# Transformer layer: retention, sparse attention, squared-ReLU MLP and gated embedding merge

A Trainium2 kernel in Tile, and a series of changes to it. Each change is traced through the code, then its result is given.

The kernel computes one layer in fp32 by splitting the operands of its dense products into a rounded `hi` and a residual `lo` of type F32R and issuing three matmuls per product in `mm3`. Most weight pieces are loaded into three `raw` slots; ScalarE makes `hi`, VectorE or GpSimd makes `lo`, and each `Item` names the parts its matmuls need and how many parts are to be split ahead. The MLP forms each 2x2 block product from seven products: `Up` pairs square the clipped sums into `T["ht"]`, and `Down` pairs add the result to `T["x1"]`, using PSUM banks `d`, `v`, `t` and `s`. After the matmuls of an item its post evacuates the bank, and `defer` moves follow-up work behind later items. Tracked reads and writes of each tile order the engines, and a tile whose tag has no free slot waits for an earlier tile's last access.

## The kernel

This version passes the check below. Parts that the changes do not touch are left out, as marked.

~~~python
from contextlib import ExitStack
import numpy as np
import concourse.bass as bass
import concourse.tile as tile
from concourse import mybir
F32 = mybir.dt.float32
F32R = mybir.dt.float32r
I32 = mybir.dt.int32
AF = mybir.ActivationFunctionType
ALU = mybir.AluOpType
AX = mybir.AxisListType
PSUM = bass.MemoryType.PSUM
P = 128
S = 512
D = 1024
KT = D // P
NH = 8
NQ = 4
EPS = 1e-6
NEG = -1e30
GELU_C = 0.7978845608028654
MAGIC = 1.5 * 2.0**23
MAGIC_HI = 1.5 * 2.0**33
# ... lines 24 to 26 left out
HALF_SHUFFLE = [(j + 16) % 32 for j in range(32)]
C_ID, C_CADD, C_C01 = 0, 128, 256
C_INVR, C_SGNR, C_INVN, C_SGNN = 288, 289, 291, 292
C_COLS = 294
G_MIX, G_MLP, G_PLE, G_GN = 0, 8, 16, 24
class Piece:
    def __init__(self, src, n=1024, width=512, keep=None, mark=0):
        self.src, self.n, self.width = src, n, width
        self.keep, self.mark = keep, mark
        self.raw, self.hi, self.lo = None, {}, {}
        self.other = ()
        self.first = None
    def load(self, sp):
        if isinstance(self.src, list):
            for i, x in enumerate(self.src):
                w = self.n // len(self.src)
                sp.dma_start(self.raw[:, i * w : (i + 1) * w], x)
        else:
            sp.dma_start(self.raw, self.src)
    def parts(self, c0=0, c1=None):
        return [(self, i) for i in range(c0 // self.width, -(-(c1 or self.n) // self.width))] if self.width else [(self, 0)]
    def cols(self, c0, c1):
        i = c0 // self.width
        c = slice(c0 - i * self.width, c1 - i * self.width)
        return self.hi[i][:, c], self.lo[i][:, c]
class Item:
    def __init__(self, cost, pe=None, post=None, parts=(), look=None, apart=False, eager=False):
        self.cost, self.pe, self.post, self.parts = cost, pe, post, tuple(parts)
        self.apart = apart
        self.eager = eager
        self.look = (4 - len(self.parts) if self.parts else 0) if look is None else look
def weave(a, b):
    ta, tb = sum(i.cost for i in a) or 1, sum(i.cost for i in b) or 1
    out, ca, cb = [], 0.0, 0.0
    a, b = list(a), list(b)
    while a or b:
        if not b or (a and ca / ta <= cb / tb):
            ca += a[0].cost
            out.append(a.pop(0))
        else:
            cb += b[0].cost
            out.append(b.pop(0))
    return out
class Op:
    def __init__(self, eng, cost, fn, deps=(), prio=0.0, take=(), give=()):
        self.eng, self.cost, self.fn, self.deps, self.prio = eng, cost, fn, [d for d in deps if d], prio
        self.take, self.give = tuple(take), tuple(give)
        self.end = None
# ... lines 75 to 110 left out
def layer_kernel(tc: tile.TileContext, a: dict, out: bass.AP):
    with ExitStack() as ctx:
        _layer_kernel(ctx, tc, a, out)
def _layer_kernel(ctx, tc, a, out):
# ... lines 115 to 118 left out
    P_ = {}
    def open_(name, **kw):
        g = tc.tile_pool(name=name, reuse_waits="tile", **kw)
        P_[name] = g.__enter__()
        open_pools[name] = g
        return P_[name]
    def close(*names):
        for n in names:
            open_pools.pop(n).__exit__(None, None, None)
# ... lines 128 to 132 left out
    def bank(tag, shape=(P, S)):
        return psp.tile(list(shape), F32, tag=tag, name="ps_" + tag, bufs={"s": 2, "t": 2}.get(tag, 1))
    psp.tile([P, 2 * S], F32, tag="s", name="ps_s", bufs=2)
# ... lines 136 to 138 left out
    def issue(p):
        if p.keep:
            if p.raw is None:
                p.raw = P_[p.keep].tile([P, p.n], F32, name=f"raw_{p.keep}_{p.mark}")
                p.load(sp)
        elif p.raw is None:
            assert pieces_[issued[0]] is p
            issued[0] += 1
            p.raw = wp.tile([P, p.n], F32, tag="raw", name="raw", bufs=3)
            p.load(sp)
    def split(n, low=True, eng=dve):
        split_part(*order[n], low, eng)
    def part_tile(p, i, c, tag):
        if p.keep:
            return P_[p.keep].tile([P, c.stop - c.start], F32R, name=f"{tag}_{p.keep}_{p.mark}_{i}")
        if p.first is not None and (p.first + i) % 6 > 3:
            return P_["ew"].tile([P, c.stop - c.start], F32R, tag=tag, name=tag, bufs=2)
        return wp.tile([P, c.stop - c.start], F32R, tag=tag, name=tag, bufs=4)
    def split_part(p, i, low=True, eng=dve):
        if not p.width and p.keep:
            return
        issue(p)
        if not p.width:
            return
        c = slice(i * p.width, min((i + 1) * p.width, p.n))
        if i not in p.hi:
            p.hi[i] = part_tile(p, i, c, "hi")
            act.activation(p.hi[i], p.raw[:, c], AF.Copy)
        if low and i not in p.lo:
            p.lo[i] = part_tile(p, i, c, "lo")
            eng.tensor_tensor(p.lo[i], p.raw[:, c], p.hi[i].bitcast(F32), op=ALU.subtract)
            if c.stop == p.n and not p.keep:
                used(p)
    def used(p):
        done.add(p)
        while issued[0] < len(pieces_) and (issued[0] < 3 or pieces_[issued[0] - 3] in done):
            issue(pieces_[issued[0]])
    def defer(fn):
        deferred.append(fn)
    def run(items):
        for it in items:
            order.extend(it.parts)
        for p, _ in order:
# ... lines 182 to 184 left out
        for it in items:
# ... lines 186 to 204 left out
            if it.post and not it.eager:
                it.post()
    def mm3(ps, sh, sl, mh, ml, first, last, again=False):
        pe.matmul(ps, sh, mh, start=first, stop=False, skip_group_check=again)
        pe.matmul(ps, sh, ml, start=False, stop=False, skip_group_check=again)
        pe.matmul(ps, sl, mh, start=False, stop=last, skip_group_check=again)
    def dense(tag, pieces, xs, post, nsub=2, off=0):
# ... lines 212 to 215 left out
        for part in np.array_split(np.arange(nk), nsub):
            mine = [mats[i] for i in part]
            new = []
            for p, c, _ in mine:
                for q in p.parts(c, c + P):
                    if q not in seen:
                        seen.add(q)
                        new.append(q)
            def go(mine=mine):
                if "ps" not in st:
                    st["ps"] = bank(tag)
# ... lines 227 to 232 left out
    def rsqrt(v, n, tag, eng=dve):
        yi = sm.tile([P, n], I32, tag=tag + "y", name="rs_y")
        q = sm.tile([P, n], F32, tag=tag + "q", name="rs_q")
        r = sm.tile([P, n], F32, tag=tag + "r", name="rs_r")
# ... lines 237 to 253 left out
    def parts(pool_, t, tag, name, late=False, **kw):
        hi = pool_.tile(list(t.shape), F32R, tag=tag + "h", name=name + "h", **kw)
        lo = pool_.tile(list(t.shape), F32R, tag=tag + "l", name=name + "l", **kw)
        act.activation(hi, t, AF.Copy)
        low = lambda: dve.tensor_tensor(lo, t, hi.bitcast(F32), op=ALU.subtract)
        if late:
            defer(low)
        else:
            low()
        return hi, lo
    T = {"blk": {}}
    cst = const.tile([P, C_COLS], F32, name="cst")
    gains = const.tile([P, 40], F32, name="gains")
    ident = cst[:, C_ID : C_ID + P]
    ident_r = const.tile([P, P], F32R, name="ident_r")
    mask_r = const.tile([P, 256], F32R, name="mask_r")
    ones = const.tile([P, 2], F32, name="ones")
    half_pi = const.tile([P, 1], F32, name="half_pi")
    gate = const.tile([P, NQ, 48], F32, name="gate")
    pp_dram = dram.tile([P, NQ, D], F32, name="pp_dram")
    wb, sums = {}, {}
    for name in ("w_mlp_up", "w_mlp_down"):
        wb[name] = a[name].rearrange("(q i) k (j c) -> i j q k c", i=2, j=2)
        sums[name] = {x: dram.tile([16, P, S], F32, name=f"{x}_{name}") for x in ("s1", "s2", "s3", "s4")}
# ... lines 278 to 287 left out
    def token_rstd(accs, tag, where="t"):
        def sums():
            ps = bank(where)
            for t in range(NQ):
                for i, acc in enumerate(accs):
                    pe.matmul(ps[:, 2 * t : 2 * t + 2], T[acc][:, t * P : (t + 1) * P], ones[:, 0:2], start=i == 0, stop=i == len(accs) - 1)
            T["ss"] = ps
        def after():
            v = sm.tile([P, NQ], F32, tag=tag + "v", name="v")
            dve.tensor_scalar(v, T["ss"][:, 0 : 2 * NQ].rearrange("p (t o) -> p t o", o=2)[:, :, 0], 1.0 / D, EPS, op0=ALU.mult, op1=ALU.add)
            T[tag] = rsqrt(v, NQ, tag)
        return Item(0.3, sums, after)
    def over_partitions(tag, dst, where="t"):
        def go():
            T["bc"] = bank(where)
            for t in range(NQ):
                pe.matmul(T["bc"][:, t * P : (t + 1) * P], T[tag][:, t : t + 1].broadcast_to([P, P]), ident, start=True, stop=True)
        return Item(0.9, go, lambda: act.activation(dst(), T["bc"], AF.Copy))
    items = []
    add = items.append
    def tables():
        H = S // 2
        def angles():
            ang, kk, kh = T["tb"] = [*(P_["n1"].tile([P, S], F32, name=f"tb{i}") for i in range(2)), P_["nx"].tile([P, S], F32, tag="nr1", name="tb2")]
# ... lines 312 to 316 left out
        def turns_():
            ang, kk, kh = T["tb"]
            dve.tensor_scalar_add(kh, kk, MAGIC_HI)
            dve.tensor_scalar_add(kh, kh, -MAGIC_HI)
            dve.tensor_tensor(kk, kk, kh, op=ALU.subtract)
# ... lines 322 to 329 left out
        def ends(n, name, cs, o):
# ... lines 331 to 338 left out
            if (name, o) == ("r", 1):
                act.activation(sm.tile([P, 1], F32, tag="tanh", name="tanh"), half_pi, AF.Tanh)
        return [Item(0, None, f) for f in (angles, turns_, lambda: folded(0), lambda: folded(1), *(lambda x=x, o=o: ends(*x, o) for x in ((0, "n", C_SGNN), (1, "r", C_SGNR)) for o in range(2)))]
    def load_positions(t):
        for i in range(2):
            sp.dma_start(t[64 * i : 64 * i + 64], a["positions"][:, i * (S // 2) : (i + 1) * (S // 2)].broadcast_to([64, S // 2]))
    table_items = tables()
    w_pp = [Piece(a["w_ple_proj"][i]) for i in range(2)]
    NV = 304
    w_nv = [Piece(a["w_nvg"][:, 3 * c : min(3 * c + 3, KT), :].rearrange("p k n -> p (k n)"), NV * min(3, KT - 3 * c), NV) for c in range(3)]
    def start():
        open_("oret", bufs=1)
        T["o_ret"] = P_["oret"].tile([P, KT, S], F32, name="o_ret")
        open_("kv", bufs=1)
        kv = P_["kv"]
        T["kc1"] = [kv.tile([P, 32 + 2 * S], F32R, name=f"kc1_{g}") for g in range(2)]
        T["kc2"] = [kv.tile([P, 32 + 2 * S], F32R, name=f"kc2_{g}") for g in range(2)]
        T["vcat"] = kv.tile([P, 2, 2, NQ, 128], F32R, name="vcat")
        T["vcmp"] = kv.tile([P, 2, 128], F32R, name="vcmp")
        hp = open_("h", bufs=1, side="right")
        T["h"] = [(hp.tile([P, S], F32R, name=f"h_hi{k}"), hp.tile([P, S], F32R, name=f"h_lo{k}")) for k in range(KT)]
        nx = open_("nx", bufs=1, side="right")
        T["cos_n"] = nx.tile([P, S], F32, name="cos_n")
        T["sin_n"] = nx.tile([P, S], F32, name="sin_n")
        ap = open_("a0", bufs=1, side="right")
        pT = ap.tile([P, 2, S], F32, name="pT")
        xT = T["xT"] = ap.tile([P, KT, S], F32, name="xT")
# ... lines 366 to 374 left out
        T["pos_i"] = nx.tile([P, S], I32, tag="nr2", name="pos_i")[:, 0 : S // 2]
# ... lines 376 to 382 left out
        T["acc"] = ap.tile([P, S], F32, name="acc")
        T["rb"] = ap.tile([P, S], F32, name="rb")
        for k in range(4):
            square_x(k)
        T["acc_b"] = ap.tile([P, S], F32, name="acc_b")
        pool.tensor_tensor(T["acc_b"], xT[:, KT - 2, :], xT[:, KT - 2, :], op=ALU.mult)
    def square_x(k):
        sq = T["acc"] if k == 0 else P_["a0"].tile([P, S], F32, tag="sq", name="sq", bufs=2)
        act.activation(sq, T["xT"][:, k, :], AF.Square)
        if k:
            dve.tensor_tensor(T["acc"], T["acc"], sq, op=ALU.add)
    add(Item(0, start))
    for nh in range(2):
        for t in range(NQ):
            def go(nh=nh, t=t):
                w = w_pp[nh]
                T["pp"] = bank("dvss"[t])
# ... lines 400 to 402 left out
            def post(nh=nh, t=t):
# ... lines 404 to 408 left out
                sb = P_["a0"].tile([P, S], F32, tag="pps", name="pp_sb", bufs=8)
# ... lines 410 to 421 left out
    def make_h(k):
        if k < KT:
            t = T["ht", k] = P_["a0"].tile([P, S], F32, tag="ht", name="ht", bufs=3)
# ... lines 425 to 430 left out
    def round_consts():
        act.activation(ident_r, ident, AF.Copy)
        act.activation(mask_r, T["mask"], AF.Copy)
    def rope_nsa(ps, scale=1.0, add=True):
        t1 = P_["nx"].tile([P, S], F32, tag="nr1", name="nr1")
        t2 = P_["nx"].tile([P, S], F32, tag="nr2", name="nr2")
# ... lines 437 to 452 left out
    for k in range(KT):
        add(Item(0, None, lambda k=k: make_h(k + 2) if k + 2 <= KT else None))
        def go(k=k):
            if k == 0:
                T["nv"] = [bank(x, (P, NV)) for x in ("d", "v", "s", "s")]
# ... lines 458 to 462 left out
    def cmp_start():
        n1 = open_("n1", bufs=1)
        T["dup"] = [n1.tile([P, 2, S], F32, name=f"dup{i}") for i in range(2)]
        T["pes"] = n1.tile([P, 2, 16], F32, name="pes")
        T["w2"] = n1.tile([P, 2, 2, 128], F32, name="w2")
        sp.dma_start(T["pes"], a["cmp_pe"])
        sp.dma_start(T["w2"], a["cmp_w2"])
        T["mask"] = n1.tile([P, 256], F32, tag="gl1", name="mask")
# ... lines 471 to 477 left out
    def load_cmp(i, c):
        p = w_cmp[i][c]
        p.raw = T["o_ret"][:, 2 * c : 2 * c + 2, :].rearrange("p a b -> p (a b)")
        sp.dma_start(p.raw, p.src)
    def blocks(i, groups=(0, 1)):
        if 0 in groups:
            T["blk"][i] = P_["n1"].tile([P, 16, 64], F32, tag="blk", name="blk")
# ... lines 485 to 493 left out
    def post_vc(ps):
        for g in range(2):
            r_ = slice(64 * g, 64 * g + 64)
            act.activation(T["dup"][1][0:64, g, :], ps[r_], AF.Copy)
            act.activation(T["dup"][1][64:128, g, 0 : S - 1], ps[r_, 1:], AF.Copy)
    def post_kc(ps):
        t1 = rope_nsa(ps)
        defer(lambda: take_kc(t1))
    def take_kc(t1):
        for g in range(2):
            r_ = slice(64 * g, 64 * g + 64)
            act.activation(T["dup"][0][0:64, g, :], t1[r_], AF.Copy)
            act.activation(T["dup"][0][64:128, g, 0 : S - 1], t1[r_, 1:], AF.Copy)
    def post_key(br):
        def post(ps):
            t1 = rope_nsa(ps, 0.125)
            defer(lambda: take(t1))
# ... lines 511 to 526 left out
    def compress(i):
# ... lines 528 to 530 left out
        for c2 in range(2):
            def go(c2=c2):
                if c2 == 0:
                    st["pc"] = bank("st"[i])
# ... lines 535 to 539 left out
            def post(c2=c2):
# ... lines 541 to 546 left out
                pc = st["pcs"] = n1.tile([64, 256], F32, tag="pcs", name="pcs")
# ... lines 548 to 550 left out
                sq = st["sq"] = n1.tile([64, 256], F32, tag="gl1", name="gl1")
# ... lines 552 to 555 left out
        def gelu():
            sq = st["sq"]
            gl = st["gl"] = P_["n1"].tile([64, 256], F32, tag="gl2", name="gl2")
# ... lines 559 to 561 left out
        def turn():
            st["pt"] = bank("st"[i], (P, 2, 64))
            for k in range(2):
                pe.transpose(st["pt"][:, k, 0:62], st["gl"][0:62, k * P : (k + 1) * P], ident[0:62, 0:62])
        def turned():
            st["ht"] = P_["n1"].tile([P, 2, 64], F32, tag="ht", name="ht")
            dve.tensor_copy(st["ht"][:, :, 0:62], st["pt"][:, :, 0:62])
# ... lines 569 to 597 left out
    def ret_start():
        open_("rt", bufs=1, side="right")
        rw = open_("rw", bufs=1, side="right")
        T["cos_r"] = rw.tile([P, S], F32, name="cos_r")
        T["sin_r"] = rw.tile([P, S], F32, name="sin_r")
    R = [dict() for _ in range(NH)]
    def rope_ret(h, which):
        def post(ps):
            rw = P_["rw"]
            t1 = rw.tile([P, S], F32, tag="t1", name="rope1")
            t2 = rw.tile([P, S], F32, tag="t2", name="rope2")
# ... lines 609 to 615 left out
    def head_dense(h):
        its = []
        def dec():
            R[h]["sil"] = P_["rw"].tile([P, 2, S], F32, tag="sil", name="sil", bufs=2)
        its.append(Item(0, dec))
        for e in range(2):
            def post_g(ps, e=e):
                th = P_["rw"].tile([P, S], F32, tag="t3", name="th")
                act.activation(th, ps, AF.Tanh, scale=0.5)
                defer(lambda: dve.scalar_tensor_tensor(R[h]["sil"][:, e, :], th, 1.0, ps, op0=ALU.add, op1=ALU.mult))
            its += dense("dv"[e], [Piece(a["w_ret_qkg"][h, 2 + e])], hs, post_g)
        wv = [Piece(a["w_ret_v"][h, c]) for c in range(2)]
        def post_v():
            vh = P_["rw"].tile([P, NQ, 256], F32R, tag="vh", name="vh")
            vl = P_["rw"].tile([P, NQ, 256], F32R, tag="vl", name="vl")
# ... lines 631 to 633 left out
            def low():
                for i in range(2):
                    o2 = slice(2 * i, 2 * i + 2)
                    dve.tensor_tensor(vl[:, o2, :], R[h]["pv"][i], vh[:, o2, :].bitcast(F32), op=ALU.subtract)
            defer(low)
        for k2 in range(4):
            def go(k2=k2):
                if k2 == 0:
                    R[h]["pv"] = [bank("d", (P, 2, 256)), bank("v", (P, 2, 256))]
                if k2 == 2:
                    R[h]["dec"] = P_["rw"].tile([P, S], F32, tag="dec", name="dec")
# ... lines 645 to 654 left out
    def head_core(h):
# ... lines 656 to 658 left out
        def inner(m2):
            def go():
                r["pi"] = [bank("t"), bank("t")]
                for i in range(2):
# ... lines 663 to 666 left out
            def post():
                for i in range(2):
                    mb = 2 * m2 + i
                    n = S - mb * P
                    t = P_["rw"].tile([P, S], F32, tag="t4", name="inn", bufs=2)
# ... lines 672 to 674 left out
        its += [inner(0), inner(1)]
        def go():
            po = r["po"] = bank("s", (P, NQ, 256))
            vh, vl = r["v"]
# ... lines 679 to 683 left out
        def post():
            po = r["po"]
            mv = sm.tile([P, NQ, 2], F32, tag="mv", name="mv")
            bs = sm.tile([P, NQ, 6], F32, tag="bs", name="bs")
# ... lines 688 to 691 left out
            ve = sm.tile([P, NQ], F32, tag="ve", name="ve")
            dve.tensor_scalar_add(ve, mv[:, :, 1], EPS)
            rs = rsqrt(ve, NQ, "gn")
            on = r["on"] = P_["rw"].tile([P, NQ, 256], F32, tag="on", name="on")
            def normed():
                for nb in range(NQ):
                    dve.tensor_scalar(on[:, nb, :], po[:, nb, :], mv[:, nb, 0:1], rs[:, nb : nb + 1], op0=ALU.subtract, op1=ALU.mult)
# ... lines 699 to 705 left out
        def gated():
            r["ret"] = []
            for e in range(2):
                t = P_["rw"].tile([P, S], F32, tag="t4", name="gated", bufs=2)
                g = G_GN + 2 * h + e
                dve.scalar_tensor_tensor(t, r["pt"][:, e, :], gains[:, g : g + 1], r["sil"][:, e, :], op0=ALU.mult, op1=ALU.mult)
                hi = P_["rt"].tile([P, S], F32R, tag=f"rth{h % 2}{e}", name="rth")
                lo = P_["rt"].tile([P, S], F32R, tag=f"rtl{h % 2}{e}", name="rtl")
# ... lines 714 to 755 left out
    copies2, adds2 = sum_steps(chunks[8:])
    def among(its, steps):
        o, n = [], 0
        for i, it in enumerate(its):
            o.append(it)
            while n < len(steps) * (i + 1) // len(its):
                o.append(Item(0, None, steps[n]))
                n += 1
        return o
# ... lines 765 to 772 left out
    def q_rope(quad, pr, ps):
        st = {}
        def turn():
            st["t"], st["t2"] = rope_nsa(ps(), add=False)
        def both():
            pool.tensor_tensor(st["t"], st["t"], st["t2"], op=ALU.add)
        def hi():
            if pr == 0:
                q_cat[quad] = P_["q"].tile([P, 4, S], F32R, tag="q", name="qcat")
# ... lines 782 to 802 left out
    def att_start():
        close("rt")
        nf = open_("nf", bufs=1, side="right")
        T["nsa"] = [nf.tile([P, 2, S], F32, name=f"nsa{i}") for i in range(4)]
        open_("th", bufs=3, side="right")
        open_("aw", bufs=1, side="right")
        T["pch"] = P_["aw"].tile([P, S], F32R, name="pch")
        act.activation(T["pch"][64:128], T["h"][0][0][64:128].bitcast(F32), AF.Copy, scale=0.0)
    add(Item(0, att_start))
    class Unit:
# ... lines 813 to 822 left out
        def begin(self):
            aw = P_["aw"]
            self.sc = aw.tile([P, 4, 32], F32, tag="sc", name="sc", bufs=4)
            self.nm = aw.tile([P, 4, 2], F32, tag="nm", name="nm", bufs=4)
            self.su = aw.tile([P, 4, 3], F32, tag="su", name="su", bufs=4)
            self.pr = aw.tile([P, 4, 2, self.nk], F32, tag=f"pr{self.qt}", name="pr")
# ... lines 829 to 848 left out
        def seen(self, j):
            return self.s[j][:, self.base : self.base + 256 * (self.qt + 1)].rearrange("p (b r j) -> p r b j", r=2, j=P)
# ... lines 851 to 866 left out
        def cmp_shift(self):
            cm = P_["aw"].tile([P, 4], F32, tag="cm", name="cm", bufs=2)
            dve.tensor_reduce(cm, self.sc, axis=AX.X, op=ALU.max)
            dve.tensor_tensor(self.sc, self.sc, cm.unsqueeze(2).broadcast_to([P, 4, 32]), op=ALU.subtract)
        def cmp_exp(self):
            act.activation(self.sc, self.sc, AF.Exp)
        def ratios(self):
            sc, su = self.sc, self.su
            dve.tensor_reduce(su[:, :, 0], sc, axis=AX.X, op=ALU.add)
            rr = self.rr = P_["aw"].tile([P, 4, 3], F32, tag="rr", name="rr", bufs=4)
            dve.reciprocal(rr, su)
        def gated(self):
# ... lines 879 to 883 left out
            pool.tensor_tensor(sc, sc, rr[:, :, 0:1].broadcast_to([P, 4, 32]), op=ALU.mult)
        def scale(self, i):
            kb, br = self.blocks[i]
            p = self.pr[:, :, br, kb * P : (kb + 1) * P]
            pool.tensor_tensor(p, p, self.rr[:, :, 1 + br : 2 + br].broadcast_to([P, 4, P]), op=ALU.mult)
        def turn_c(self):
            self.ptc = bank("t")
            for j in range(4):
                pe.transpose(self.ptc[0:32, j * P : (j + 1) * P], self.sc[:, j, :], ident)
        def high_c(self):
            act.activation(T["pch"][0:32], self.ptc[0:32], AF.Copy)
        def low_c(self):
            dve.tensor_tensor(T["pch"][32:64], self.ptc[0:32], T["pch"][0:32].bitcast(F32), op=ALU.subtract)
        def out_c(self):
            self.po = bank("v")
            pe.matmul(self.po, T["vcmp"][:, self.g, :], T["pch"], start=True, stop=False)
# ... lines 900 to 904 left out
        def high(self, i):
            hi = P_["aw"].tile([P, S], F32R, tag="pth", name="pth", bufs=2)
            act.activation(hi, self.t[i], AF.Copy)
            self.pt[i] = [hi]
        def low(self, i):
            lo = P_["aw"].tile([P, S], F32R, tag="ptl", name="ptl", bufs=2)
            dve.tensor_tensor(lo, self.t[i], self.pt[i][0].bitcast(F32), op=ALU.subtract)
            self.pt[i].append(lo)
# ... lines 913 to 918 left out
        def take_low(self):
            self.ol = P_["aw"].tile([64, S], F32, tag="ol", name="ol")
            act.activation(self.ol, self.po[64:128], AF.Copy)
# ... lines 922 to 929 left out
            def op(*x, **kw):
                out.append(Op(*x, prio=index, **kw))
                return out[-1]
# ... lines 933 to 965 left out
        def op(*x, prio=prio, **kw):
            out.append(Op(*x, prio=prio, **kw))
            return out[-1]
# ... lines 969 to 981 left out
    def gate_ret(n, prio):
        o = lambda: T["o_ret"][:, n, :]
        def post(op, ps, last, first):
            th = op("act", 0.48, lambda: act.activation(ps(), ps(), AF.Tanh, scale=0.5), [last])
            op("dve", 0.66, lambda: dve.scalar_tensor_tensor(o(), ps(), 1.0, o(), op0=ALU.add, op1=ALU.mult), [th], give=[("d", first)])
        return fill_ops(Piece(a["w_merge_gate"][n]), prio, post)
    th = {}
    def gate_nsa(n, prio):
        def tanh(ps):
            th[n] = P_["th"].tile([P, S], F32, tag="th", name="th")
            act.activation(th[n], ps(), AF.Tanh, scale=0.5)
        def post(op, ps, last, first):
            op("act", 0.48, lambda: tanh(ps), [last], give=[("d", first)])
        return fill_ops(Piece(a["w_merge_gate"][8 + n]), prio, post)
    q_done = {0: [], 1: [], 2: [], 3: []}
    q_taken = {}
    def q_fill(i, prio):
        quad, pr = i // 2, i % 2
        def post(op, ps, last, first):
            rope, both, hi, lo = q_rope(quad, pr, ps)
            r = op("dve", 2.0, rope, [last], take=["nr"], give=[("d", first)])
# ... lines 1003 to 1047 left out
    BANKS = ("d", "v", "t", "t", "s", "s")
    turn_ = [2]
    def next_bank():
        turn_[0] += 1
        return BANKS[turn_[0] % len(BANKS)]
    add(Item(0, merge_start))
    def nsa_parts(quad):
        for p in range(2):
            T["nsa_p"].append(parts(P_["np"], T["nsa"][quad][:, p, :], f"n{quad}{p}", "np"))
    def gate_items(n):
        def post(ps):
            th[n] = P_["mw"].tile([P, S], F32, tag="th", name="th", bufs=3 + 2)
            act.activation(th[n], ps, AF.Tanh, scale=0.5)
        return dense(next_bank(), [Piece(a["w_merge_gate"][8 + n])], hs, post)
    def merge_items(n):
        def post_m(ps):
            t = P_["mw"].tile([P, S], F32, tag="t", name="mt")
            dve.scalar_tensor_tensor(t, th[n], 1.0, ps, op0=ALU.add, op1=ALU.mult)
            dve.tensor_tensor(t, t, T["o_ret"][:, n, :], op=ALU.add)
            hi = P_["mp"].tile([P, S], F32R, name=f"m_hi{n}")
            lo = P_["mp"].tile([P, S], F32R, name=f"m_lo{n}")
# ... lines 1069 to 1078 left out
    def out_start():
        close("mw", "np", "th", "nf", "nx", "h")
        xp = open_("xp", bufs=1, side="right")
        T["x1"] = [xp.tile([P, S], F32, name=f"x1_{n}") for n in range(KT)]
        T["rb2"] = xp.tile([P, S], F32, name="rb2")
        T["gt"] = {}
        for k in range(KT // 2):
            for i in range(4):
                T["gt"][i, k] = [xp.tile([P, S], F32R, tag=f"gt{x}{i}{k}", name="gt") for x in "hl"]
# ... lines 1088 to 1091 left out
    SEVEN = ("x00", "x10", "x11", "t1", "t2", "t3", "t4")
    def seventh(x, k, of="gt"):
        i = SEVEN.index(x)
        hi, lo = T[of][i // 2, k]
        c = slice(i % 2 * (S // 2), i % 2 * (S // 2) + S // 2)
        return hi[:, c], lo[:, c]
    def taken(x, k, v, sign=1.0, of="gt"):
        hi, lo = seventh(x, k, of)
        act.activation(hi, v, AF.Copy, scale=sign)
        if sign == 1.0:
            defer(lambda: dve.tensor_tensor(lo, v, hi.bitcast(F32), op=ALU.subtract))
        else:
            defer(lambda: dve.scalar_tensor_tensor(lo, v, sign, hi.bitcast(F32), op0=ALU.mult, op1=ALU.subtract))
    def combined(n, g):
        x = T["x1"][n]
        H = S // 2
        k = n % 4
        if n < 4:
            t = T["gf32"][k] = P_["gp"].tile([P, S], F32, name=f"gf{k}")
            act.activation(t, x, AF.Copy, scale=gains[:, g + n : g + n + 1])
            taken("x00", k, t[:, :H])
            def differ():
                d = T["gd", k] = P_["gp"].tile([P, H], F32, name=f"gd{k}")
                dve.tensor_tensor(d, t[:, :H], t[:, H:], op=ALU.subtract)
                taken("t1", k, d)
            differ()
            return
        t = P_["ew"].tile([P, S], F32, tag="t1", name="gf")
        act.activation(t, x, AF.Copy, scale=gains[:, g + n : g + n + 1])
        t0, d = T["gf32"][k], T["gd", k]
        taken("x10", k, t[:, :H])
        taken("x11", k, t[:, H:])
        pool.tensor_tensor(d, d, t[:, H:], op=ALU.add)
        pool.tensor_tensor(t0[:, H:], t[:, H:], t0[:, H:], op=ALU.subtract)
        pool.tensor_tensor(t0[:, :H], d, t[:, :H], op=ALU.subtract)
        def rest():
            taken("t2", k, d, -1.0)
            taken("t3", k, t0[:, H:])
            taken("t4", k, t0[:, :H])
        defer(rest)
    def gained(n, g, acc, mlp=False):
        x = T["x1"][n]
        if mlp:
            combined(n, g)
        else:
            hi, lo = T["gx"][n]
            gc = gains[:, g + n : g + n + 1]
            act.activation(hi, x, AF.Copy, scale=gc)
            defer(lambda: dve.scalar_tensor_tensor(lo, x, gc, hi.bitcast(F32), op0=ALU.mult, op1=ALU.subtract))
        if n == 0:
            T[acc] = P_["ew"].tile([P, S], F32, tag="acc" if mlp else "acc2", name="acc", bufs=2 if mlp else 1)
            act.activation(T[acc], x, AF.Square)
        else:
            sq = P_["ew"].tile([P, S], F32, tag="sq" if mlp else "sq2", name="sq", bufs=2)
            act.activation(sq, x, AF.Square)
            dve.tensor_tensor(T[acc], T[acc], sq, op=ALU.add)
    for n in range(KT):
        def load_x(n=n):
            T["xs", n] = P_["ew"].tile([P, S], F32, tag="xs", name="xs")
            sp.dma_start(T["xs", n], a["xT"][:, n, :])
        def post_x(ps, n=n):
            dve.tensor_tensor(T["x1"][n], ps, T["xs", n], op=ALU.add)
            defer(lambda: gained(n, G_MLP, "acc1", True))
        add(Item(0, load_x))
        items += dense(next_bank(), [Piece(a["w_out"][n])], (lambda: ms, KT), post_x)
    H = S // 2
    class Pair:
        def __init__(self, name, q):
            self.q = q
            w, t = wb[name], sums[name]
            self.w = {"m1": w[0, 0, q], "m2": w[0, 1, q], "p4": w[1, 1, q], "p5": t["s1"][q], "p6": t["s2"][q], "p7": t["s3"][q], "p3": t["s4"][q]}
        def product(self, name, piece, col):
            ps_, x, first = {"p5": ("b", "t1", True), "m1": ("a", "x00", True), "m2": ("c", "x10", True), "p6": ("a", "t2", False), "p3": ("b", "x11", False),
                             "p7": ("a", "t3", False), "p4": ("a", "t4", False)}[name]
            def go():
                if first:
                    tag = {"a": "dv"[self.q % 2], "b": "t", "c": "s"}[ps_]
                    setattr(self, ps_, bank(tag, (P, H)))
                ps = getattr(self, ps_)
                for k in range(4):
                    mm3(ps, *piece.cols(col + k * P, col + k * P + P), *seventh(x, k, self.of), first and k == 0, k == 3, not first)
            return Item(1.4, go, getattr(self, "after_" + name), piece.parts(col, col + S), 5)
        def after_p5(self):
            self.s5 = P_["ew"].tile([P, H], F32, tag="sq", name="s5")
            act.activation(self.s5, self.b, AF.Copy)
        def after_m1(self):
            self.s = P_["ew"].tile([P, S], F32, tag="xs", name="s12")
            act.activation(self.s[:, :H], self.a, AF.Copy)
        def after_m2(self):
            self.r0 = P_["ew"].tile([P, S], F32, tag="t1", name="r0")
            dve.tensor_tensor(self.r0[:, :H], self.c, self.s[:, :H], op=ALU.add)
        def after_p6(self):
            act.activation(self.s[:, H:], self.a, AF.Copy)
        def after_p3(self):
            dve.tensor_tensor(self.r0[:, H:], self.b, self.s[:, H:], op=ALU.add)
            self.row0()
        def after_p7(self):
            self.r1 = P_["ew"].tile([P, S], F32, tag="acc", name="r1")
            dve.tensor_tensor(self.r1[:, H:], self.a, self.s5, op=ALU.add)
            self.half1()
        def after_p4(self):
            self.row1()
    class Up(Pair):
        of = "gt"
        def row0(self):
            k, r0 = self.q % 4, self.r0
            d = self.d = P_["ew"].tile([P, H], F32, tag="hd", name="hd", bufs=2)
            if k == 0:
                hid_start()
            dve.scalar_tensor_tensor(r0, r0, 0.0, r0, op0=ALU.max, op1=ALU.mult)
            pool.tensor_tensor(d, r0[:, :H], r0[:, H:], op=ALU.subtract)
            taken("x00", k, r0[:, :H], of="ht")
            defer(lambda: taken("t1", k, d, of="ht"))
        def half1(self):
            n = self.r1[:, H:]
            dve.scalar_tensor_tensor(n, n, 0.0, n, op0=ALU.min, op1=ALU.mult)
            taken("x11", self.q % 4, n, of="ht")
        def row1(self):
            k, d, r0, r1 = self.q % 4, self.d, self.r0, self.r1
            act.activation(r1[:, :H], self.a, AF.Copy)
            dve.scalar_tensor_tensor(r1[:, :H], r1[:, :H], 0.0, r1[:, :H], op0=ALU.min, op1=ALU.mult)
            taken("x10", k, r1[:, :H], of="ht")
            d2 = P_["ew"].tile([P, H], F32, tag="hd", name="hd", bufs=2)
            pool.tensor_tensor(d2, d, r1[:, H:], op=ALU.add)
            pool.tensor_tensor(r0[:, H:], r1[:, H:], r0[:, H:], op=ALU.subtract)
            pool.tensor_tensor(r0[:, :H], d2, r1[:, :H], op=ALU.subtract)
            def rest():
                taken("t2", k, d2, -1.0, "ht")
                taken("t3", k, r0[:, H:], of="ht")
                taken("t4", k, r0[:, :H], of="ht")
            defer(lambda: defer(rest))
    def hid_start():
        T["ht"] = {(i, k): [P_["hid"].tile([P, S if i < 3 else H], F32R, tag=f"h{x}{i}{k}", name="ht") for x in "hl"] for k in range(4) for i in range(4)}
    class Down(Pair):
        of = "ht"
        def added(self, n, r, op):
            dve.tensor_tensor(r, r, T["rb2"], op=ALU.mult)
            x = T["x1"][n]
            dve.tensor_tensor(x, x, r, op=op)
            if self.q // 4 == NQ - 1:
                defer(lambda: gained(n, G_PLE, "acc2"))
        def row0(self):
            self.added(2 * (self.q % 4), self.r0, ALU.add)
        def half1(self):
            pass
        def row1(self):
            act.activation(self.r1[:, :H], self.a, AF.Copy)
            self.added(2 * (self.q % 4) + 1, self.r1, ALU.subtract)
    def seven(kind, name, qt):
        qs = [kind(name, 4 * qt + i) for i in range(4)]
        order_ = [("p5", 0), ("m1", 0), ("p5", 1), ("m1", 1), ("m2", 0)] if kind is Up else [("m1", 0), ("p5", 0), ("m1", 1), ("p5", 1), ("m2", 0)]
        for i in range(2):
            order_ += [("p6", i)] + [("m1", i + 1)] * (i > 0) + [("p3", i), ("p7", i), ("p5", i + 2), ("m2", i + 1), ("p4", i)]
        order_ += [("p6", 2), ("m1", 3), ("p3", 2), ("m2", 3), ("p7", 2), ("p6", 3), ("p4", 2), ("p7", 3), ("p3", 3), ("p4", 3)]
        assert len(set(order_)) == len(order_) == 28
        pooled = {(x, i) for x in ("m2", "p3") for i in range(4)} | ({("p7", 3)} if kind is Up else {("m1", 0), ("m1", 1)})
        out_ = []
        for i in range(0, 28, 2):
            pc = Piece([qs[q].w[x] for x, q in order_[i : i + 2]])
            pc.first, T["part"] = T["part"], T["part"] + 2
            pc.other = {c for c in range(2) if order_[i + c] in pooled}
            out_ += [qs[q].product(x, pc, c * S) for c, (x, q) in enumerate(order_[i : i + 2])]
        return out_
    def over_squared():
        it = over_partitions("n1", lambda: T["rb2"], "s")
        it.post = lambda: act.activation(T["rb2"], T["bc"], AF.Square)
        return it
    def mlp_start():
        close("gp", "mp", "oret")
        fp = open_("fp", bufs=1)
        T["gf"] = fp.tile([P, D], F32, name="gf")
        T["ss2"] = fp.tile([P, NQ, 3], F32, name="ss2")
        open_("hid", bufs=1)
    def gx_start():
        T["gx"] = [tuple(P_["xp"].tile([P, S], F32R, tag=f"gt{x}{i % 4}{i // 4}", name="gx") for x in "hl") for i in range(KT)]
    def load_pp():
        xp = P_["xp"]
        free = [f"gt{x}{i}{k}" for k in (2, 3) for i in range(4) for x in "hl"]
        T["x2"] = [xp.tile([P, S], F32R, tag=free[i], name="x2t").bitcast(F32) for i in range(8)]
        T["pp8"] = [xp.tile([P, S], F32R, tag=free[8 + i], name="ppx").bitcast(F32) for i in range(8)]
    def one_pp(i):
        if i < 8:
            sp.dma_start(T["pp8"][i], pp_dram[:, i // 2, i % 2 * S : i % 2 * S + S])
        else:
            sp.dma_start(T["gf"], a["norm_final_g"].broadcast_to([P, D]))
    def x2(t, c0, c1):
        i = c0 // S
        return T["x2"][2 * t + i][:, c0 - i * S : c1 - i * S]
    def pp(t, c0, c1):
        i = c0 // S
        return T["pp8"][2 * t + i][:, c0 - i * S : c1 - i * S]
    add(Item(0, mlp_start))
    T["part"] = 0
    u0 = seven(Up, "w_mlp_up", 0)
    items += u0[:8] + [token_rstd(("acc1",), "n1", "s")] + u0[8:14] + [over_squared()] + u0[14:]
    items += seven(Down, "w_mlp_down", 0)
    items += seven(Up, "w_mlp_up", 1)
    items[merge_at:] = among(items[merge_at:], adds2)
    items += seven(Down, "w_mlp_down", 1)
    for qt in (2, 3):
        items += seven(Up, "w_mlp_up", qt)
        dn = seven(Down, "w_mlp_down", qt)
        items += [*dn[:4], Item(0, gx_start), Item(0, load_pp), *among(dn[4:], [lambda i=i: one_pp(i) for i in range(9)])] if qt == 3 else dn
    for it in items[-6:]:
        it.look = 3
    def ple_start():
        close("hid")
        open_("fw", bufs=1)
        for p in w_pg[1]:
            issue(p)
    add(Item(0, ple_start))
    def turn_x(t, f2):
        f = slice(f2 * S, (f2 + 1) * S)
        def go():
            T["xt"] = bank("t")
            for k in range(4):
                pe.transpose(T["xt"][:, k * P : (k + 1) * P], T["x1"][4 * f2 + k][:, t * P : (t + 1) * P], ident)
        return Item(0.44, go, lambda: dve.tensor_tensor(x2(t, f.start, f.stop), T["xt"], pp(t, f.start, f.stop), op=ALU.add))
    def rhalf():
        T["rh"] = sm.tile([P, NQ], F32, tag="rh", name="rh")
        dve.tensor_scalar_mul(T["rh"], T["n2"], 0.5)
    pw = {}
    def finish(t, c0, c1, ps, col, gained_=True):
# ... lines 1315 to 1317 left out
        def gate_():
            st["th"] = P_["ew"].tile([P, S], F32, tag="t1", name="pth")
            act.activation(st["th"][:, : c1 - c0], ps(), AF.Tanh, scale=T["rh"][:, t : t + 1])
        def take():
            th = st["th"][:, : c1 - c0]
            dve.tensor_tensor(th, th, pp(t, c0, c1), op=ALU.mult)
            dve.tensor_tensor(x(), x(), th, op=ALU.add)
        def square():
            sq = P_["ew"].tile([P, S], F32, tag="sq", name="sq")
# ... lines 1327 to 1330 left out
    def deliver(t, cols):
        st = {}
        def factors():
            ss = T["ss2"][:, t, :]
            v = sm.tile([P, 1], F32, tag="fv", name="fv")
# ... lines 1336 to 1339 left out
        def scaled():
            r = st["r"]
            if t < 2:
                o = P_["fw"].tile([P, D], F32, tag="o", name="o", bufs=2)
                o0, o1 = (o[:, i * S : i * S + S] for i in range(2))
            else:
                o0, o1 = (P_["ew"].tile([P, S], F32, tag=("xs", "acc")[t - 2], name="o") for _ in range(2))
# ... lines 1347 to 1356 left out
        return factors, scaled
    w_pg = [[Piece(a["w_ple_gate"][nh, c], keep="fw" if nh else None, mark=c) for c in range(4)] for nh in range(2)]
    def ple(nh, t, k, ps, c0=0, c1=S):
        kk = k % 2
        w = w_pg[nh][k // 2].cols(kk * S + c0, kk * S + c1)
        mm3(ps[:, : c1 - c0], T["gx"][k][0][:, t * P : (t + 1) * P], T["gx"][k][1][:, t * P : (t + 1) * P], *w, k == 0, k == KT - 1)
    first = []
    for k in range(KT):
        for t in range(NQ):
            def go(k=k, t=t):
                if k == t == 0:
                    for i, x in enumerate(("d", "v", "s", "s")):
                        pw[0, i] = bank(x)
                ple(0, t, k, pw[0, t])
            first.append(Item(0.65, go, None, [(w_pg[0][k // 2], k % 2)] if t == 0 else ()))
            if k > 1 and t % 2:
                first.append(Item(0.0, None, lambda i=2 * (k - 2) + t // 2: split_part(w_pg[1][i // 2], i % 2, True, pool)) if 2 * (k - 2) + t // 2 < 8 else Item(0))
    turns = [turn_x(t, f2) for f2 in range(2) for t in range(NQ)]
    items += weave(first[:16], turns[:4])
    items += [token_rstd(("acc2",), "n2"), Item(0, None, rhalf)]
    items += weave(first[16:], turns[4:])
    behind = []
    f_ = [finish(t, 0, S, lambda t=t: pw[0, t], 0) for t in range(NQ)]
# ... lines 1380 to 1384 left out
    for t in range(NQ):
        for c0, c1 in ([(0, S)] if t < NQ - 1 else [(0, S // 2), (S // 2, S)]):
            for k2 in range(4):
                def go(t=t, c0=c0, c1=c1, k2=k2):
                    if k2 == 0:
                        pw[1, t, c0] = bank(next(banks))
                    for k in (2 * k2, 2 * k2 + 1):
                        ple(1, t, k, pw[1, t, c0], c0, c1)
                add(Item(1.3, go))
                for _ in range(2):
                    if behind:
                        add(Item(0, None, behind.pop(0)))
            gate_, take, square = finish(t, S + c0, S + c1, lambda t=t, c0=c0, n=c1 - c0: pw[1, t, c0][:, :n], 1 + (c0 > 0), c0 == 0)
            if t == NQ - 1 and c0 == 0:
                behind.extend([gate_, take])
                held = square
# ... lines 1401 to 1408 left out
def _tiles(w):
    k, n = w.shape
    return w.reshape(k // D, KT, P, n // P, P).transpose(0, 3, 2, 1, 4).reshape(k // D, n // P, P, KT * P)
def _wide(w, n, kt):
    k, m = w.shape
    return w.reshape(k // (P * kt), kt, P, m // n, n).transpose(3, 0, 2, 1, 4).reshape(m // n, k // (P * kt), P, kt * n)
# ... lines 1415 to 1425 left out
    def inv(dim):
        e = np.arange(0, dim, 2, dtype=np.float32) / np.float32(dim)
        return (10000.0 ** -(e.astype(np.float64))).astype(np.float32)
# ... lines 1429 to 1444 left out
    def rot(v):
        return v.reshape(D, -1, 64)[:, :, perm].reshape(D, -1)
    def cols(v):
        return v.reshape(-1, P).T
    def w1(v, pm):
        return v.reshape(16, 2, 64, 256)[:, :, pm, :].reshape(16, P, 256).reshape(4, 4, P, 256).transpose(0, 2, 1, 3).reshape(4, P, 1024)
    def pe_(v, pm):
        return v.reshape(16, 2, 64)[:, :, pm].reshape(16, P).T
    def w2(v):
        return np.concatenate([v, v], 1).reshape(2, P, P).transpose(1, 0, 2)
# ... lines 1455 to 1482 left out
def kernel(**inputs):
# ... lines 1484 to 1487 left out
    for name, v in layout(**{k: np.asarray(v) for k, v in inputs.items()}).items():
        v = np.ascontiguousarray(v)
        arrays[f"in_{name}_dram"] = v
        aps[name] = nc.dram_tensor(f"in_{name}_dram", v.shape, mybir.dt.from_np(v.dtype), kind="ExternalInput").ap()
    out = nc.dram_tensor("out_0_dram", (S, D), F32, kind="ExternalOutput").ap()
# ... lines 1493 to 1497 left out
~~~

## The check

Each version is built for the chip and then run in the instruction-level simulator with its race detector on. The run must end, and the outputs must be finite and agree with the reference within bounds. A version can fail by a data race (a PSUM bank conflict among them), a semaphore race, a deadlock, NaN or inf, wrong values, a read of memory that it has not written, or a refusal by the build. The simulator fills memory that was never written with NaN and refuses most reads of bytes that still belong to an earlier tile. Tile gives a tile its slot at its first write; tiles of one tag take their slots in the order in which the code first writes them, while other ready work may be reordered; a deadlock over slots is found when the kernel is built.

## Change 1, to the kernel above

~~~diff
--- before.py
+++ after.py
@@ -1137,12 +1137,12 @@
             hi, lo = T["gx"][n]
             gc = gains[:, g + n : g + n + 1]
             act.activation(hi, x, AF.Copy, scale=gc)
-            defer(lambda: dve.scalar_tensor_tensor(lo, x, gc, hi.bitcast(F32), op0=ALU.mult, op1=ALU.subtract))
+            dve.scalar_tensor_tensor(lo, x, gc, hi.bitcast(F32), op0=ALU.mult, op1=ALU.subtract)
         if n == 0:
             T[acc] = P_["ew"].tile([P, S], F32, tag="acc" if mlp else "acc2", name="acc", bufs=2 if mlp else 1)
             act.activation(T[acc], x, AF.Square)
         else:
-            sq = P_["ew"].tile([P, S], F32, tag="sq" if mlp else "sq2", name="sq", bufs=2)
+            sq = P_["ew"].tile([P, S], F32, tag="sq", name="sq")
             act.activation(sq, x, AF.Square)
             dve.tensor_tensor(T[acc], T[acc], sq, op=ALU.add)
     for n in range(KT):
@@ -1170,7 +1170,7 @@
                 ps = getattr(self, ps_)
                 for k in range(4):
                     mm3(ps, *piece.cols(col + k * P, col + k * P + P), *seventh(x, k, self.of), first and k == 0, k == 3, not first)
-            return Item(1.4, go, getattr(self, "after_" + name), piece.parts(col, col + S), 5)
+            return Item(1.4, go, getattr(self, "after_" + name), piece.parts(col, col + S))
         def after_p5(self):
             self.s5 = P_["ew"].tile([P, H], F32, tag="sq", name="s5")
             act.activation(self.s5, self.b, AF.Copy)
~~~

In `gained`, the residual into `lo` is written at once and every `sq` uses the ew pool's default slots under one tag, while `product` drops its explicit lookahead of 5 for `Item`'s default. Two things are to be checked: whether `s5` and `gained`'s `sq` can always get slots of tag `sq` without waiting in a circle, and whether each product's weight parts are split before its matmuls.

`Down` runs `m1`, `p5` of pair 0, `m1`, `p5` of pair 1, then `m2`, `p6`, `p3`, `p7` of pair 0, `p5` of pair 2, `m2` of pair 1 and `p4` of pair 0. Each `after_p5` takes an `sq` slot, read last in `after_p7`. At the eleventh product, `p4` of pair 0, the `s5` tiles of pairs 1 and 2 fill the tag's slots, two if the pool's default is the `bufs=2` that `gained` gave this tag before. In the last quarter `row1` then defers `gained(1, ...)`, whose `act.activation(sq, x, AF.Square)` needs a third.

Pair 1's `s5` is read at the fifteenth product by VectorE's add in `after_p7`. That add stands behind `dve.tensor_tensor(T[acc], T[acc], sq, op=ALU.add)`, which needs `sq`. The kernel's `tc.manual_schedule()` makes both engines issue their instructions in the order written, so `sq` waits for `s5`, and the reader of `s5` waits for `sq`. Pair 2's `s5` is read later still.

With one part, `look` is 3, and a product's own part still precedes its matmuls. Splits behind these two instructions never run, so their `raw` tiles stay held and loading stops too.

Verdict: it deadlocks.

Result: the version deadlocked.

~~~text
DeadlockException: Deadlock detected!
Tile sq_13427 (needed by I-13428, InstActivation from kernel.py::1146) is waiting for a slot of tag 'sq' (without tag= or offset=, a tile's tag is its name) of pool 'ew' (bufs=2); all of that tag's slots are held by s5_13227, s5_13362.
Tile raw_13465 (needed by I-13466, InstDMACopy from kernel.py::43) is waiting for a slot of tag 'raw' (without tag= or offset=, a tile's tag is its name) of pool 'wp' (bufs=3); all of that tag's slots are held by raw_13334, raw_13379, raw_13420.
If the tiles on a line above must be live at the same time, raise bufs= for their tag or give some of them another tag.
  line 1493, in kernel: with tile.TileContext(nc) as tc:
~~~

## Change 2, to the kernel above

~~~diff
--- before.py
+++ after.py
@@ -1237,21 +1237,28 @@
         def row1(self):
             act.activation(self.r1[:, :H], self.a, AF.Copy)
             self.added(2 * (self.q % 4) + 1, self.r1, ALU.subtract)
-    def seven(kind, name, qt):
+    def steps_of(kind, name, qt):
         qs = [kind(name, 4 * qt + i) for i in range(4)]
         order_ = [("p5", 0), ("m1", 0), ("p5", 1), ("m1", 1), ("m2", 0)] if kind is Up else [("m1", 0), ("p5", 0), ("m1", 1), ("p5", 1), ("m2", 0)]
         for i in range(2):
             order_ += [("p6", i)] + [("m1", i + 1)] * (i > 0) + [("p3", i), ("p7", i), ("p5", i + 2), ("m2", i + 1), ("p4", i)]
-        order_ += [("p6", 2), ("m1", 3), ("p3", 2), ("m2", 3), ("p7", 2), ("p6", 3), ("p4", 2), ("p7", 3), ("p3", 3), ("p4", 3)]
+        order_ += [("p6", 2), ("m1", 3), ("p3", 2), ("m2", 3), ("p6", 3), ("p7", 2), ("p3", 3), ("p4", 2), ("p7", 3), ("p4", 3)]
         assert len(set(order_)) == len(order_) == 28
         pooled = {(x, i) for x in ("m2", "p3") for i in range(4)} | ({("p7", 3)} if kind is Up else {("m1", 0), ("m1", 1)})
+        return [(qs[i], x, (x, i) in pooled) for x, i in order_]
+    def mlp():
+        flat, ends = [], []
+        for qt in range(NQ):
+            for kind, name in ((Up, "w_mlp_up"), (Down, "w_mlp_down")):
+                more = steps_of(kind, name, qt)
+                flat = flat[:-1] + more[:1] + flat[-1:] + more[1:] if flat else more
+                ends.append(len(flat))
         out_ = []
-        for i in range(0, 28, 2):
-            pc = Piece([qs[q].w[x] for x, q in order_[i : i + 2]])
-            pc.first, T["part"] = T["part"], T["part"] + 2
-            pc.other = {c for c in range(2) if order_[i + c] in pooled}
-            out_ += [qs[q].product(x, pc, c * S) for c, (x, q) in enumerate(order_[i : i + 2])]
-        return out_
+        for i in range(0, len(flat), 2):
+            pc = Piece([pair.w[x] for pair, x, _ in flat[i : i + 2]])
+            pc.first, pc.other = i, {c for c in range(2) if flat[i + c][2]}
+            out_ += [flat[i + c][0].product(flat[i + c][1], pc, c * S) for c in range(2)]
+        return [out_[i:j] for i, j in zip([0] + ends, ends)]
     def over_squared():
         it = over_partitions("n1", lambda: T["rb2"], "s")
         it.post = lambda: act.activation(T["rb2"], T["bc"], AF.Square)
@@ -1281,18 +1288,13 @@
         i = c0 // S
         return T["pp8"][2 * t + i][:, c0 - i * S : c1 - i * S]
     add(Item(0, mlp_start))
-    T["part"] = 0
-    u0 = seven(Up, "w_mlp_up", 0)
-    items += u0[:8] + [token_rstd(("acc1",), "n1", "s")] + u0[8:14] + [over_squared()] + u0[14:]
-    items += seven(Down, "w_mlp_down", 0)
-    items += seven(Up, "w_mlp_up", 1)
+    st_ = mlp()
+    items += st_[0][:8] + [token_rstd(("acc1",), "n1", "s")] + st_[0][8:14] + [over_squared()] + st_[0][14:] + st_[1] + st_[2]
     items[merge_at:] = among(items[merge_at:], adds2)
-    items += seven(Down, "w_mlp_down", 1)
-    for qt in (2, 3):
-        items += seven(Up, "w_mlp_up", qt)
-        dn = seven(Down, "w_mlp_down", qt)
-        items += [*dn[:4], Item(0, gx_start), Item(0, load_pp), *among(dn[4:], [lambda i=i: one_pp(i) for i in range(9)])] if qt == 3 else dn
-    for it in items[-6:]:
+    items += sum(st_[3:7], [])
+    dn = st_[7]
+    items += [*dn[:4], Item(0, gx_start), Item(0, load_pp), *among(dn[4:], [lambda i=i: one_pp(i) for i in range(9)])]
+    for it in dn[-6:]:
         it.look = 3
     def ple_start():
         close("hid")
~~~

The 28-step lists become one sequence, exchanging each phase's last product with the next phase's first, and the tail of `order_` runs `p6` and `p3` of pair 3 earlier. Two things are to be checked: whether every `T["ht"]` half is written before a `Down` product reads it, and whether `d2` in `row1` can get an `hd` slot given the `d` tiles live then.

`flat[:-1] + more[:1] + flat[-1:] + more[1:]` puts `Down`'s `m1` of pair 0 between `Up`'s `p7` and `p4` of pair 3. That `m1` reads only `x00`, whose last block `row0` fills at `p3` of pair 3, three products earlier. `p5` reads `t1` five products after that `p3`. `m2` reads `x10` four products after `p4` of pair 3, and `p6` reads `t2` five after it. The halves are written in time.

Tag `hd` has `bufs=2`; `row0` writes `d` after `p3` and `row1` writes `d2` after `p4`. The new tail runs `("p3", 2)`, then `("p3", 3)`, then `("p4", 2)`, so at pair 2's `row1` both slots hold `d` tiles, of pairs 2 and 3.

`pool.tensor_tensor(d2, d, r1[:, H:], op=ALU.add)` of pair 2 needs a slot. Pair 2's `d` cannot be freed first, because this instruction reads it. Pair 3's `d` is held until pair 3's `row1` reads it, in the instruction that first writes pair 3's `d2`, and the tag's order puts that write after pair 2's `d2`. Neither slot can come free.

Verdict: it deadlocks.

Result: the version deadlocked.

~~~text
DeadlockException: Deadlock detected!
Tile hd_9382 (needed by I-9383, InstTensorTensor from kernel.py::1215) is waiting for a slot of tag 'hd' (without tag= or offset=, a tile's tag is its name) of pool 'ew' (bufs=2); all of that tag's slots are held by hd_9266, hd_9354.
Tile raw_9424 (needed by I-9425, InstDMACopy from kernel.py::43) is waiting for a slot of tag 'raw' (without tag= or offset=, a tile's tag is its name) of pool 'wp' (bufs=3); all of that tag's slots are held by raw_9285, raw_9327, raw_9372.
Tile ps_v_9484 (needed by I-9485, InstMatmult from kernel.py::208) is waiting for a slot of tag 'v' of pool 'psp' (bufs=1); all of that tag's slots are held by ps_v_9221.
If the tiles on a line above must be live at the same time, raise bufs= for their tag or give some of them another tag.
[cut]
~~~

## Change 3, to the kernel above

~~~diff
--- before.py
+++ after.py
@@ -1208,15 +1208,14 @@
             taken("x11", self.q % 4, n, of="ht")
         def row1(self):
             k, d, r0, r1 = self.q % 4, self.d, self.r0, self.r1
-            act.activation(r1[:, :H], self.a, AF.Copy)
-            dve.scalar_tensor_tensor(r1[:, :H], r1[:, :H], 0.0, r1[:, :H], op0=ALU.min, op1=ALU.mult)
+            act.activation(r1[:, :H], self.a, AF.Relu, scale=-1.0)
+            act.activation(r1[:, :H], r1[:, :H], AF.Square)
             taken("x10", k, r1[:, :H], of="ht")
-            d2 = P_["ew"].tile([P, H], F32, tag="hd", name="hd", bufs=2)
-            pool.tensor_tensor(d2, d, r1[:, H:], op=ALU.add)
+            pool.tensor_tensor(d, d, r1[:, H:], op=ALU.add)
             pool.tensor_tensor(r0[:, H:], r1[:, H:], r0[:, H:], op=ALU.subtract)
-            pool.tensor_tensor(r0[:, :H], d2, r1[:, :H], op=ALU.subtract)
+            pool.tensor_tensor(r0[:, :H], d, r1[:, :H], op=ALU.subtract)
             def rest():
-                taken("t2", k, d2, -1.0, "ht")
+                taken("t2", k, d, -1.0, "ht")
                 taken("t3", k, r0[:, H:], of="ht")
                 taken("t4", k, r0[:, :H], of="ht")
             defer(lambda: defer(rest))
@@ -1227,9 +1226,9 @@
         def added(self, n, r, op):
             dve.tensor_tensor(r, r, T["rb2"], op=ALU.mult)
             x = T["x1"][n]
-            dve.tensor_tensor(x, x, r, op=op)
+            (pool if self.q < 12 else dve).tensor_tensor(x, x, r, op=op)
             if self.q // 4 == NQ - 1:
-                defer(lambda: gained(n, G_PLE, "acc2"))
+                defer(lambda: defer(lambda: gained(n, G_PLE, "acc2")))
         def row0(self):
             self.added(2 * (self.q % 4), self.r0, ALU.add)
         def half1(self):
@@ -1237,21 +1236,28 @@
         def row1(self):
             act.activation(self.r1[:, :H], self.a, AF.Copy)
             self.added(2 * (self.q % 4) + 1, self.r1, ALU.subtract)
-    def seven(kind, name, qt):
+    def steps_of(kind, name, qt):
         qs = [kind(name, 4 * qt + i) for i in range(4)]
         order_ = [("p5", 0), ("m1", 0), ("p5", 1), ("m1", 1), ("m2", 0)] if kind is Up else [("m1", 0), ("p5", 0), ("m1", 1), ("p5", 1), ("m2", 0)]
         for i in range(2):
             order_ += [("p6", i)] + [("m1", i + 1)] * (i > 0) + [("p3", i), ("p7", i), ("p5", i + 2), ("m2", i + 1), ("p4", i)]
-        order_ += [("p6", 2), ("m1", 3), ("p3", 2), ("m2", 3), ("p7", 2), ("p6", 3), ("p4", 2), ("p7", 3), ("p3", 3), ("p4", 3)]
+        order_ += [("p6", 2), ("m1", 3), ("p3", 2), ("m2", 3), ("p6", 3), ("p7", 2), ("p3", 3), ("p4", 2), ("p7", 3), ("p4", 3)]
         assert len(set(order_)) == len(order_) == 28
         pooled = {(x, i) for x in ("m2", "p3") for i in range(4)} | ({("p7", 3)} if kind is Up else {("m1", 0), ("m1", 1)})
+        return [(qs[i], x, (x, i) in pooled) for x, i in order_]
+    def mlp():
+        flat, ends = [], []
+        for qt in range(NQ):
+            for kind, name in ((Up, "w_mlp_up"), (Down, "w_mlp_down")):
+                more = steps_of(kind, name, qt)
+                flat = flat[:-1] + more[:1] + flat[-1:] + more[1:] if flat else more
+                ends.append(len(flat))
         out_ = []
-        for i in range(0, 28, 2):
-            pc = Piece([qs[q].w[x] for x, q in order_[i : i + 2]])
-            pc.first, T["part"] = T["part"], T["part"] + 2
-            pc.other = {c for c in range(2) if order_[i + c] in pooled}
-            out_ += [qs[q].product(x, pc, c * S) for c, (x, q) in enumerate(order_[i : i + 2])]
-        return out_
+        for i in range(0, len(flat), 2):
+            pc = Piece([pair.w[x] for pair, x, _ in flat[i : i + 2]])
+            pc.first, pc.other = i, {c for c in range(2) if flat[i + c][2]}
+            out_ += [flat[i + c][0].product(flat[i + c][1], pc, c * S) for c in range(2)]
+        return [out_[i:j] for i, j in zip([0] + ends, ends)]
     def over_squared():
         it = over_partitions("n1", lambda: T["rb2"], "s")
         it.post = lambda: act.activation(T["rb2"], T["bc"], AF.Square)
@@ -1281,18 +1287,14 @@
         i = c0 // S
         return T["pp8"][2 * t + i][:, c0 - i * S : c1 - i * S]
     add(Item(0, mlp_start))
-    T["part"] = 0
-    u0 = seven(Up, "w_mlp_up", 0)
-    items += u0[:8] + [token_rstd(("acc1",), "n1", "s")] + u0[8:14] + [over_squared()] + u0[14:]
-    items += seven(Down, "w_mlp_down", 0)
-    items += seven(Up, "w_mlp_up", 1)
+    st_ = mlp()
+    items += st_[0][:8] + [token_rstd(("acc1",), "n1", "s")] + st_[0][8:14] + [over_squared()] + st_[0][14:] + st_[1] + st_[2]
     items[merge_at:] = among(items[merge_at:], adds2)
-    items += seven(Down, "w_mlp_down", 1)
-    for qt in (2, 3):
-        items += seven(Up, "w_mlp_up", qt)
-        dn = seven(Down, "w_mlp_down", qt)
-        items += [*dn[:4], Item(0, gx_start), Item(0, load_pp), *among(dn[4:], [lambda i=i: one_pp(i) for i in range(9)])] if qt == 3 else dn
-    for it in items[-6:]:
+    items += sum(st_[3:7], [])
+    dn = st_[7]
+    items += [*dn[:4], Item(0, gx_start), Item(0, load_pp), *among(dn[4:], [lambda i=i: one_pp(i) for i in (0, 2, 4, 6)])]
+    late_pp = [lambda i=i: one_pp(i) for i in (1, 3, 5, 7, 8)]
+    for it in dn[-6:]:
         it.look = 3
     def ple_start():
         close("hid")
@@ -1372,7 +1374,7 @@
             if k > 1 and t % 2:
                 first.append(Item(0.0, None, lambda i=2 * (k - 2) + t // 2: split_part(w_pg[1][i // 2], i % 2, True, pool)) if 2 * (k - 2) + t // 2 < 8 else Item(0))
     turns = [turn_x(t, f2) for f2 in range(2) for t in range(NQ)]
-    items += weave(first[:16], turns[:4])
+    items += among(weave(first[:16], turns[:4]), late_pp)
     items += [token_rstd(("acc2",), "n2"), Item(0, None, rhalf)]
     items += weave(first[16:], turns[4:])
     behind = []
~~~

The phases are joined and the tail reordered, `row1` squares on ScalarE and updates `d` in place, some residual adds move to GpSimd, `gained` is deferred twice, and some `one_pp` loads come later. Two things are to be checked: whether the deferred `taken("t1", ...)` reads `d` before `row1` overwrites it, and whether each `T["pp8"]` tile is loaded before `turn_x` reads it.

`row0` defers `taken("t1", k, d, of="ht")`; ScalarE's copy to `hi` comes with it, and the VectorE `lo` is deferred once more. The last read of `d` for `t1` is thus two deferrals after `p3`. `p4` follows `p3` by four products for pairs 0 and 1, by five for pair 2, and by four for pair 3, since `Down`'s first `m1` stands before that `p4`. The reads are written first, so `pool.tensor_tensor(d, d, r1[:, H:], op=ALU.add)` is ordered behind them. `row1` takes no further `hd` tile, so pairs 2 and 3 fit two slots. `Relu` with `scale=-1.0`, then `Square`, equals min(a, 0) times a.

`turn_x(t, f2)` reads `T["pp8"][2 * t + f2]`. The turns with `f2` 0 need tiles 0, 2, 4 and 6, all loaded among `dn[4:]`. `among` has placed all five `late_pp` steps by the last item of `weave(first[:16], turns[:4])`, because `len(steps) * (i + 1) // len(its)` is then 5. Tiles 1, 3, 5 and 7 are therefore written before `turns[4:]`, their only turns.

Verdict: it passes the check.

Result: the version passed the check.

## Change 4, to the kernel above

~~~diff
--- before.py
+++ after.py
@@ -1195,7 +1195,7 @@
         of = "gt"
         def row0(self):
             k, r0 = self.q % 4, self.r0
-            d = self.d = P_["ew"].tile([P, H], F32, tag="hd", name="hd", bufs=2)
+            d = self.d = P_["ew"].tile([P, H], F32, tag="hd", name="hd")
             if k == 0:
                 hid_start()
             dve.scalar_tensor_tensor(r0, r0, 0.0, r0, op0=ALU.max, op1=ALU.mult)
@@ -1208,18 +1208,17 @@
             taken("x11", self.q % 4, n, of="ht")
         def row1(self):
             k, d, r0, r1 = self.q % 4, self.d, self.r0, self.r1
-            act.activation(r1[:, :H], self.a, AF.Copy)
+            dve.tensor_copy(r1[:, :H], self.a)
             dve.scalar_tensor_tensor(r1[:, :H], r1[:, :H], 0.0, r1[:, :H], op0=ALU.min, op1=ALU.mult)
             taken("x10", k, r1[:, :H], of="ht")
-            d2 = P_["ew"].tile([P, H], F32, tag="hd", name="hd", bufs=2)
-            pool.tensor_tensor(d2, d, r1[:, H:], op=ALU.add)
+            pool.tensor_tensor(d, d, r1[:, H:], op=ALU.add)
             pool.tensor_tensor(r0[:, H:], r1[:, H:], r0[:, H:], op=ALU.subtract)
-            pool.tensor_tensor(r0[:, :H], d2, r1[:, :H], op=ALU.subtract)
+            pool.tensor_tensor(r0[:, :H], d, r1[:, :H], op=ALU.subtract)
             def rest():
-                taken("t2", k, d2, -1.0, "ht")
+                taken("t2", k, d, -1.0, "ht")
                 taken("t3", k, r0[:, H:], of="ht")
                 taken("t4", k, r0[:, :H], of="ht")
-            defer(lambda: defer(rest))
+            defer(rest)
     def hid_start():
         T["ht"] = {(i, k): [P_["hid"].tile([P, S if i < 3 else H], F32R, tag=f"h{x}{i}{k}", name="ht") for x in "hl"] for k in range(4) for i in range(4)}
     class Down(Pair):
~~~

`row1` copies its PSUM half on VectorE, accumulates into `d` instead of a second tile, and defers `rest` once, while `hd` takes the ew pool's default slot count. Two things are to be checked: whether the deferred `taken("t1", ...)` has read `d` before `row1` overwrites it, and whether the next `d` can get an `hd` slot given the deferred reads of the previous one.

`row0` defers `taken("t1", k, d, of="ht")`, and `taken` defers `dve.tensor_tensor(lo, v, hi.bitcast(F32), op=ALU.subtract)` again, so `lo` reads `d` two deferrals after `p3`. For pairs 0, 1 and 2 `p4` comes four products after `p3`. For pair 3 `order_` ends `("p3", 3), ("p4", 3)`, so `row1` is the post of the very next product. Its `pool.tensor_tensor(d, d, r1[:, H:], op=ALU.add)` is written ahead of that second deferral. The tracked order therefore gives `lo` the updated `d`, and `hi` plus `lo` sums to `d + r1[:, H:]` instead of `d`.

For `hd`, `open_("ew", bufs=2, side="right")` makes the pool's default two. Pair 2's `d` comes ten products after `p4` of pair 0, and pair 3's nine after `p4` of pair 1; the deferred reads of the old tiles are written long before, and no circle forms.

`Down`'s `p5` multiplies the wrong `t1` at k = 3 in every quarter. Its sum enters `r0[:, H:]` and, through `s5`, `r1[:, H:]`, so every `T["x1"]` tile receives finite but wrong additions without a race.

Verdict: it gives wrong values.

Result: the version gave wrong values.

~~~text
output 0 (1, 512, 1024): relative error 3.450e-01 (under 2e-2 is asked for); farthest at (0, 425, 135): -19.558780670166016 for 39.52971649169922
~~~

## Change 5, on top of change 3

~~~diff
--- before.py
+++ after.py
@@ -1208,8 +1208,8 @@
             taken("x11", self.q % 4, n, of="ht")
         def row1(self):
             k, d, r0, r1 = self.q % 4, self.d, self.r0, self.r1
-            act.activation(r1[:, :H], self.a, AF.Relu, scale=-1.0)
-            act.activation(r1[:, :H], r1[:, :H], AF.Square)
+            act.activation(r1[:, :H], self.a, AF.Copy)
+            dve.scalar_tensor_tensor(r1[:, :H], r1[:, :H], 0.0, r1[:, :H], op0=ALU.min, op1=ALU.mult)
             taken("x10", k, r1[:, :H], of="ht")
             pool.tensor_tensor(d, d, r1[:, H:], op=ALU.add)
             pool.tensor_tensor(r0[:, H:], r1[:, H:], r0[:, H:], op=ALU.subtract)
@@ -1226,9 +1226,9 @@
         def added(self, n, r, op):
             dve.tensor_tensor(r, r, T["rb2"], op=ALU.mult)
             x = T["x1"][n]
-            (pool if self.q < 12 else dve).tensor_tensor(x, x, r, op=op)
+            dve.tensor_tensor(x, x, r, op=op)
             if self.q // 4 == NQ - 1:
-                defer(lambda: defer(lambda: gained(n, G_PLE, "acc2")))
+                defer(lambda: gained(n, G_PLE, "acc2"))
         def row0(self):
             self.added(2 * (self.q % 4), self.r0, ALU.add)
         def half1(self):
@@ -1292,8 +1292,7 @@
     items[merge_at:] = among(items[merge_at:], adds2)
     items += sum(st_[3:7], [])
     dn = st_[7]
-    items += [*dn[:4], Item(0, gx_start), Item(0, load_pp), *among(dn[4:], [lambda i=i: one_pp(i) for i in (0, 2, 4, 6)])]
-    late_pp = [lambda i=i: one_pp(i) for i in (1, 3, 5, 7, 8)]
+    items += [*dn[:4], Item(0, gx_start), Item(0, load_pp), *among(dn[4:], [lambda i=i: one_pp(i) for i in range(9)])]
     for it in dn[-6:]:
         it.look = 3
     def ple_start():
@@ -1374,7 +1373,7 @@
             if k > 1 and t % 2:
                 first.append(Item(0.0, None, lambda i=2 * (k - 2) + t // 2: split_part(w_pg[1][i // 2], i % 2, True, pool)) if 2 * (k - 2) + t // 2 < 8 else Item(0))
     turns = [turn_x(t, f2) for f2 in range(2) for t in range(NQ)]
-    items += among(weave(first[:16], turns[:4]), late_pp)
+    items += weave(first[:16], turns[:4])
     items += [token_rstd(("acc2",), "n2"), Item(0, None, rhalf)]
     items += weave(first[16:], turns[4:])
     behind = []
~~~

The squaring in `row1`, the residual add in `added`, the deferral of `gained` and the `one_pp` placement return to their earlier form; the joined phases, reordered tail and in-place `d` stay. Two things are to be checked: whether both halves of `t1` are taken from `d` before `row1` overwrites it, and whether `row1`'s deferred `rest` fills `T["ht"]` before the next `Down` products read it.

For one pair, `t1` needs two reads of `d`: ScalarE's copy to `hi`, one deferral after `row0`, and VectorE's subtraction for `lo`, one deferral later. Between `p3` of pairs 0 and 1 and their `p4` stand `p7`, `p5` and `m2`; for pair 2 they are `m2` and `p6` of pair 3, its own `p7`, and `p3` of pair 3; for pair 3 they are `p4` of pair 2, `p7` and `Down`'s `m1`. Three or four products cover two deferrals, so both reads are written before `pool.tensor_tensor(d, d, r1[:, H:], op=ALU.add)`, and the tracked order keeps them ahead of it.

`rest` is deferred twice and each of its `lo` parts a third time. The critical block is k = 3, made at `Up`'s `p4` of pair 3. After it `Down` issues `p5`, `m1`, `p5`, `m2`, `p6`: `m2` is the first reader of `x10`, four products on, and `p6` the first of `t2`, five on. `t3` is read by `p7` seven products on and `t4` by `p4` ten on. Three deferrals end before the fifth product, so each half is written ahead of its matmuls.

Verdict: it passes the check.

Result: the version passed the check.
